# A change to a kernel

A Trainium2 kernel in Tile for eight cores. Each change is traced through the code before it is run; then its result is given, and at the end why.

## The inputs

From the reference program:

~~~python
D_MODEL = 1024
BATCH = 1
SEQ = 1024
DEPTH = 1
CHUNK = 64
CONV_DIM = 512
CONV_WIDTH = 31
SB_HEADS = 8
SB_HEAD_DIM = 64
SB_DIM = SB_HEADS * SB_HEAD_DIM
Q_BLOCK = 128
N_BRANCH = 2
PEER_HEADS = 8
PEER_KEY_DIM = 256
PEER_HALF = PEER_KEY_DIM // 2
N_KEYS = 128
N_EXPERTS = N_KEYS * N_KEYS
PEER_TOPK = 16
TOKEN_BLOCK = 128
LN_EPS = 1e-5
DEEPNORM_ALPHA = (2.0 * DEPTH) ** 0.25
DEEPNORM_BETA = (8.0 * DEPTH) ** -0.25
COL_CONV = 0
COL_Q = COL_CONV + 2 * CONV_DIM
COL_K = COL_Q + SB_DIM
COL_V = COL_K + SB_DIM
COL_GATE = COL_V + SB_DIM
IN_COLS = COL_GATE + N_BRANCH * D_MODEL
kernel_name = "hybrid_conv_stickbreak_peer_deepnorm"
_drawn_inputs = setup_float32
def setup_float32(seed: int = 0) -> dict:
    key = jax.random.key(0)
    ks = jax.random.split(key, 24)
    L, D = DEPTH, D_MODEL
    f32 = jnp.float32
    nrm = lambda k, shape, s: jax.random.normal(k, shape, f32) * s
    x = jax.random.normal(ks[0], (BATCH, SEQ, D), f32)
    w_in = nrm(ks[1], (L, D, IN_COLS), D ** -0.5)
    col_scale = jnp.ones((IN_COLS,), f32).at[COL_V:COL_GATE].set(DEEPNORM_BETA)
    w_in = w_in * col_scale
    b_in = nrm(ks[2], (L, IN_COLS), 0.02)
    conv_w_dw = nrm(ks[3], (L, CONV_WIDTH, CONV_DIM), CONV_WIDTH ** -0.5)
    conv_b_dw = nrm(ks[4], (L, CONV_DIM), 0.02)
    conv_ln_g = 1.0 + nrm(ks[5], (L, CONV_DIM), 0.02)
    conv_ln_b = nrm(ks[6], (L, CONV_DIM), 0.02)
    conv_w_pw2 = nrm(ks[7], (L, CONV_DIM, D), DEEPNORM_BETA * CONV_DIM ** -0.5)
    conv_b_pw2 = nrm(ks[8], (L, D), 0.02)
    sb_w_o = nrm(ks[9], (L, SB_DIM, D), DEEPNORM_BETA * SB_DIM ** -0.5)
    w_out = nrm(ks[10], (L, D, D), DEEPNORM_BETA * D ** -0.5)
    b_out = nrm(ks[11], (L, D), 0.02)
    ln1_g = 1.0 + nrm(ks[12], (L, D), 0.02)
    ln1_b = nrm(ks[13], (L, D), 0.02)
    peer_w_q = nrm(ks[14], (L, D, PEER_HEADS * PEER_KEY_DIM), D ** -0.5)
    peer_keys_1 = nrm(ks[15], (L, PEER_HEADS, N_KEYS, PEER_HALF), PEER_HALF ** -0.5)
    peer_keys_2 = nrm(ks[16], (L, PEER_HEADS, N_KEYS, PEER_HALF), PEER_HALF ** -0.5)
    peer_u = nrm(ks[17], (L, N_EXPERTS, D), D ** -0.5)
    peer_v = nrm(ks[18], (L, N_EXPERTS, D), DEEPNORM_BETA)
    ln2_g = 1.0 + nrm(ks[19], (L, D), 0.02)
    ln2_b = nrm(ks[20], (L, D), 0.02)
    return {"x": x, "w_in": w_in, "b_in": b_in,
            "conv_w_dw": conv_w_dw, "conv_b_dw": conv_b_dw,
            "conv_ln_g": conv_ln_g, "conv_ln_b": conv_ln_b,
            "conv_w_pw2": conv_w_pw2, "conv_b_pw2": conv_b_pw2,
            "sb_w_o": sb_w_o, "w_out": w_out, "b_out": b_out,
            "ln1_g": ln1_g, "ln1_b": ln1_b,
            "peer_w_q": peer_w_q, "peer_keys_1": peer_keys_1, "peer_keys_2": peer_keys_2,
            "peer_u": peer_u, "peer_v": peer_v,
            "ln2_g": ln2_g, "ln2_b": ln2_b}
def setup_float32(seed=0):
    import zlib
    import numpy as np
    out = dict(_drawn_inputs(seed))
    spreads = {}
    factors = {'b_in': 3.204,
     'conv_b_dw': 3.484,
     'conv_ln_g': 4.199,
     'conv_ln_b': 4.323,
     'conv_b_pw2': 2.834,
     'ln2_g': 2.836,
     'ln2_b': 2.949}
    for name, (base, spread) in spreads.items():
        noise = np.random.default_rng([zlib.crc32(name.encode()), seed]).standard_normal(out[name].shape)
        drawn = base * np.exp(spread * noise) if base else spread * noise
        out[name] = __import__('jax').numpy.asarray(drawn.astype(out[name].dtype))
    for name, factor in factors.items():
        out[name] = (out[name] * factor).astype(out[name].dtype)
    return out
def setup_inputs():
    return {k: jnp.asarray(v).astype(jnp.bfloat16) for k, v in setup_float32(0).items()}
~~~

## The kernel

This version passes the check below. Parts that the changes do not touch are left out, as marked.

~~~python
import concourse.bass as bass
from concourse import mybir
from concourse.masks import make_identity
from concourse.kernels.custom_comms.mesh import (
    tile_mesh_allgather_device,
    tile_mesh_alltoall_device,
)
BF = mybir.dt.bfloat16
F32 = mybir.dt.float32
I32 = mybir.dt.int32
ALU = mybir.AluOpType
AF = mybir.ActivationFunctionType
GROUPS = [list(range(8))]
ALPHA = 2.0 ** 0.25
EPS = 1e-5
KB = 1024
CORES = ("core_a", "core_b", "hbm")
def input_shard_spec():
    return {
        "conv_w_dw": (None, None, CORES),
        "conv_b_dw": (None, CORES),
        "peer_u": (None, CORES, None),
        "peer_v": (None, CORES, None),
    }
def kernel(tc, ins, outs):
# ... lines 26 to 30 left out
    arena = tc.alloc_tile_pool(name="arena", bufs=1)
    cst = tc.alloc_tile_pool(name="cst", bufs=1)
    pp = tc.alloc_tile_pool(name="pp", bufs=1, space=bass.MemoryType.PSUM)
    def at(shape, dt, off, name):
        return arena.tile(shape, dt, name=name, offset=off)
    def ps_g(name="pg"):
        return pp.tile([128, 512], F32, name=name, tag="g", bufs=2)
    def ps_o(name="po"):
        return pp.tile([128, 512], F32, name=name, tag="o", bufs=2)
    def ps_z(name="pz"):
        return pp.tile([128, 512], F32, name=name, tag="z", bufs=2)
    def ps_a(name):
        return pp.tile([128, 512], F32, name=name, tag="a", bufs=1)
    def ps_t(shape, name="pt", tag="t"):
        return pp.tile(shape, BF, name=name, tag=tag, bufs={"t": 1, "a": 1, "o": 2, "g": 2}[tag])
    class Region:
        def __init__(self, base, limit):
            self.off, self.limit, self.map = base, limit, {}
        def tile(self, shape, dt, name, bufs=1):
            if name not in self.map:
                n = mybir.dt.size(dt)
                for d in shape[1:]:
                    n *= d
                n = (n + 31) // 32 * 32
                self.map[name] = self.off
                self.off += n * bufs
                assert self.off <= self.limit, (name, self.off / KB)
            return arena.tile(shape, dt, name=name, tag=name, offset=self.map[name], bufs=bufs)
    RA = Region(120 * KB, 157 * KB)
    RT = Region(136 * KB, 157 * KB)
    RR = Region(136 * KB, 157 * KB)
    RP = Region(157 * KB, 165 * KB)
    RB = Region(165 * KB, 190 * KB)
    RS = Region(96 * KB, 120 * KB)
    UT = at([128, 8, 2048], BF, 0, "UT")
    for nm, n in (("fA1", 2048), ("fB1", 2048), ("fD1", 2048), ("h11", 2048)):
# ... lines 67 to 74 left out
    wc = RA.tile([128, 8, 320], BF, name="wc")
    hT2 = RA.tile([128, 1056], BF, name="hT2")
# ... lines 77 to 86 left out
    rows = cst.tile([65, 2048], BF, name="rows")
    nc.vector.memset(rows[:], 0.0)
    for dup in range(2):
        nc.gpsimd.dma_start(out=rows[64:65, 320 + 64 * dup:384 + 64 * dup], in_=ins["conv_b_dw"][:, :])
    nc.gpsimd.dma_start(out=rows[64:65, 448:704], in_=ins["b_in"][:, bass.ds(pid * 256 + 2560, 256)])
    nc.gpsimd.dma_start(out=rows[32:33, 0:1024], in_=ins["conv_b_pw2"][:, :])
    RE = Region(148 * KB + 512, 157 * KB)
    borow = RE.tile([1, 1024], BF, name="borow")
    nc.gpsimd.dma_start(out=borow[:], in_=ins["b_out"][:, :])
    e0 = cst.tile([65, 128], BF, name="e0")
    e1 = cst.tile([65, 64], BF, name="e1")
    e12 = cst.tile([65, 64], BF, name="e12")
    e2 = cst.tile([65, 512], BF, name="e2")
# ... lines 100 to 103 left out
    vecs = cst.tile([64, 128], BF, name="vecs")
    nc.vector.memset(vecs[:], 0.0)
    nc.sync.dma_start(out=rows[64:65, 0:320].rearrange("o (s c) -> o s c", s=5), in_=ins["b_in"][:, 0:2560].rearrange("o (s c) -> o s c", s=5)[:, :, bass.ds(pid * 64, 64)])
    nc.sync.dma_start(out=vecs[0:8, :], in_=ins["ln1_g"][0].rearrange("(k p) -> k p", p=128))
    nc.sync.dma_start(out=vecs[8:16, :], in_=ins["ln1_b"][0].rearrange("(k p) -> k p", p=128))
    nc.sync.dma_start(out=vecs[16:24, 0:64], in_=ins["conv_ln_g"][0].rearrange("(k p) -> k p", p=64))
    nc.sync.dma_start(out=vecs[24:32, 0:64], in_=ins["conv_ln_b"][0].rearrange("(k p) -> k p", p=64))
    nc.sync.dma_start(out=vecs[32:63, 0:64], in_=ins["conv_w_dw"][0])
    for n in range(4, 8):
        nc.sync.dma_start(out=xsb[:, n, :], in_=xr[:, n, :])
    xo = at([128, 1024], BF, 112 * KB, "xo")
    for c in range(2):
        nc.sync.dma_start(out=xo[64 * c:64 * c + 64, :], in_=x[bass.ds(pid * 64 + 512 * c, 64), :])
    warm = cst.tile([128, 1], F32, name="warm")
    nc.gpsimd.memset(warm[:], 0.0)
    nc.scalar.activation(out=warm[:], in_=warm[:], func=AF.Sigmoid)
    bulk_dmas = []
    def bulk(dst, src, after=None):
        d = nc.sync.dma_start(out=dst, in_=src)
        bulk_dmas.append(d)
        if after is not None:
            tc.add_manual_dep(
                d.ins, after.ins.name,
                mybir.DependencyInfo(mybir.DependencyClass.Sync, mybir.DependencyReason.DATA), reason="after an exchange")
        if len(bulk_dmas) > 2:
            tc.add_manual_dep(
                d.ins, bulk_dmas[-3].ins.name,
                mybir.DependencyInfo(mybir.DependencyClass.Sync, mybir.DependencyReason.DATA), reason="bulk load pacing")
    def behind(inst, prev):
        tc.add_manual_dep(
            inst.ins, prev.ins.name,
            mybir.DependencyInfo(mybir.DependencyClass.NoSync, mybir.DependencyReason.DATA), reason="issue order")
    def load_proj_w():
        for br, src in ((1, ins["sb_w_o"][0]), (0, ins["conv_w_pw2"][0])):
            sr = src.rearrange("(k p) n -> p k n", p=128)
            for hf in range(2):
                bulk(wpo[br][:, 2 * hf:2 * hf + 2, :], sr[:, 2 * hf:2 * hf + 2, :])
        wor = ins["w_out"][0].rearrange("(k p) n -> p k n", p=128)
        for hf in range(4):
            bulk(wout[:, 2 * hf:2 * hf + 2, :], wor[:, 2 * hf:2 * hf + 2, :])
    def load_wq(ks):
        sr = ins["peer_w_q"][0].rearrange("(k p) c -> p k c", p=128)
        for k in ks:
            bulk(wq[k][:], sr[:, k], sst[5] if k == 4 else None)
    ur = ins["peer_u"][0].rearrange("(i p) d -> p i d", p=128)
    ident = cst.tile([128, 128], BF, name="ident")
    make_identity(nc, ident[:])
    maskneg = cst.tile([128, 128], BF, name="maskneg")
    nc.gpsimd.memset(maskneg[:], 0.0)
    nc.gpsimd.affine_select(out=maskneg[:], in_=maskneg[:], pattern=[[-1, 128]], compare_op=ALU.is_gt, fill=-1e30, base=0, channel_multiplier=1)
    iota_i = cst.tile([128, 128], I32, name="iota_i")
    nc.gpsimd.iota(iota_i[:], [[1, 128]], base=0, channel_multiplier=0)
    TCH = 8
    iota_r = cst.tile([128, 128, TCH], BF, name="iota_r")
    nc.gpsimd.iota(iota_r[:], [[1, 128], [0, TCH]], base=0, channel_multiplier=0, allow_small_or_imprecise_dtypes=True)
    ones_c = cst.tile([64, 64], BF, name="ones_c")
    nc.gpsimd.memset(ones_c[:], 1.0 / 512)
    ones_d = cst.tile([128, 128], BF, name="ones_d")
    nc.gpsimd.memset(ones_d[:], 1.0 / 1024)
    sel = cst.tile([128, 4, 64], BF, name="sel")
    nc.gpsimd.memset(sel[:], 0.0)
    def row_selectors():
        for m in range(4):
            nc.vector.tensor_copy(
                sel[:, m, 16 * m:16 * m + 16],
                ident[:].rearrange("p (r t) -> p t r", t=16)[:, :, 0],
            )
        for r in range(1, 8):
            for m in range(4):
                nc.vector.tensor_tensor(
                    out=sel[:, m, 16 * m:16 * m + 16], in0=sel[:, m, 16 * m:16 * m + 16],
                    in1=ident[:, 16 * r:16 * r + 16], op=ALU.add)
    vT = cst.tile([128, 64], F32, name="vT")
    vTb = cst.tile([128, 64], BF, name="vTb")
    cgh = cst.tile([64, 16], F32, name="cgh")
    dg = cst.tile([128, 16, 128], BF, name="dg")
    def vectors():
        pt = ps_t([128, 64])
        nc.tensor.transpose(out=pt[:], in_=vecs[:], identity=ident[0:64, 0:64])
        nc.vector.tensor_copy(vT[:], pt[:])
        nc.vector.tensor_copy(vTb[:], pt[:])
        nc.vector.tensor_scalar(out=cgh[:], in0=vT[0:64, 16:32], scalar1=0.5, scalar2=None, op0=ALU.mult)
        idb = ident[0:64, 0:64].unsqueeze(1)
        for pi, po, j0, j1, tap in ((0, 0, 0, 16, 32), (1, 0, 0, 15, 33), (0, 1, 1, 16, 33), (1, 1, 0, 16, 32)):
            n = j1 - j0
            nc.gpsimd.tensor_tensor(
                out=dg[64 * pi:64 * pi + 64, j0:j1, 64 * po:64 * po + 64], in0=idb.to_broadcast([64, n, 64]),
                in1=vTb[0:64, tap:tap + 2 * n - 1:2].unsqueeze(2).to_broadcast([64, n, 64]), op=ALU.mult)
    def xpose8(dst, src_fn, eng, tag="t"):
        p = ps_t([128, 8, 128], tag=tag)
        for k in range(8):
            nc.tensor.transpose(out=p[:, k, :], in_=src_fn(k), identity=ident[:])
        if eng == "v":
            nc.vector.tensor_copy(dst, p[:])
        else:
            nc.scalar.copy(dst, p[:])
    qT = RA.tile([64, 1024], BF, name="qT")
    kT = RA.tile([64, 1024], BF, name="kT")
    vS = at([128, 8, 64], BF, 164 * KB, "vS")
    nc.gpsimd.memset(dg[64:128, 15, 0:64], 0.0)
    nc.gpsimd.memset(dg[0:64, 0, 64:128], 0.0)
    nc.gpsimd.memset(hT2[:, 0:30], 0.0)
    nc.gpsimd.memset(hT2[:, 1052:1056], 0.0)
    comb = [RP.tile([128, 512], BF, name=f"comb{c}") for c in range(2)]
    P = [RA.tile([128, 1032], F32, f"P{i}") for i in range(2)]
    for i in range(2):
        nc.gpsimd.memset(P[i][:, 0:1], 1.0)
    def px(n, eng, tag):
        xpose8(xT[:, :, 128 * n:128 * n + 128], lambda k: xsb[:, n, 128 * k:128 * k + 128], eng, tag)
    def proj_qk(c):
        cs = slice(512 * c, 512 * c + 512)
        pq = ps_g("pqk")
        for k in range(8):
            nc.tensor.matmul(pq[:], lhsT=wc[:, k, 128:256], rhs=xT[:, k, cs], start=(k == 0), stop=False)
        nc.tensor.matmul(pq[:], lhsT=rows[:, 128:256], rhs=e2[:], start=False, stop=True)
        if c == 0:
            nc.vector.tensor_scalar(out=qT[:, cs], in0=pq[0:64, :], scalar1=0.125, scalar2=None, op0=ALU.mult)
        else:
            nc.scalar.mul(qT[:, cs], pq[0:64, :], 0.125)
        nc.scalar.copy(kT[:, cs], pq[64:128, :])
    def proj_v(c):
        pv = ps_g("pv")
        for b in range(4):
            o = pv[:, 64 * b:64 * b + 64]
            for k in range(8):
                nc.tensor.matmul(o, lhsT=xT[:, k, 512 * c + 128 * b:512 * c + 128 * b + 128], rhs=wc[:, k, 256:320], start=(k == 0), stop=False)
            nc.tensor.matmul(o, lhsT=e2[:, 0:128], rhs=rows[:, 256:320], start=False, stop=True)
        (nc.scalar.copy if c else nc.vector.tensor_copy)(vS[:, 4 * c:4 * c + 4, :], pv[:, 0:256].rearrange("p (b d) -> p b d", b=4))
    glu = {}
    def proj_glu(c):
        cs = slice(512 * c, 512 * c + 512)
        pa = ps_g("pag")
        for k in range(8):
            nc.tensor.matmul(pa[:], lhsT=wc[:, k, 0:128], rhs=xT[:, k, cs], start=(k == 0), stop=False)
        nc.tensor.matmul(pa[:], lhsT=rows[:, 0:128], rhs=e2[:], start=False, stop=True)
        glu[c] = pa,
    def glu_gate(c):
        pa, = glu[c]
        sg = RA.tile([128, 512], F32, name="att", bufs=2)[0:64]
        nc.scalar.activation(out=sg[:], in_=pa[64:128, :], func=AF.Sigmoid)
        glu[c] = pa, sg
    def glu_mul(c):
        pa, sg = glu[c]
        nc.vector.tensor_tensor(out=hT2[0:64, 30 + 512 * c:542 + 512 * c], in0=pa[0:64, :], in1=sg[:], op=ALU.mult)
        nc.vector.tensor_tensor(out=hT2[64:128, 29 + 512 * c:541 + 512 * c], in0=pa[0:64, :], in1=sg[:], op=ALU.mult)
    cst_ = {}
    def conv(c, j0, j1):
        if j0 == 0:
            cst_[c] = ps_g("pconv")[:, 0:256]
        pc = cst_[c]
        for j in range(j0, j1):
            o = 512 * c + 2 * j
            nc.tensor.matmul(pc, lhsT=dg[:, j, :], rhs=hT2[:, o:o + 511:2], start=(j == 0), stop=False)
        if j1 == 16:
            nc.tensor.matmul(pc, lhsT=rows[:, 320:448], rhs=e2[:, 0:256], start=False, stop=True)
            for par in range(2):
                nc.scalar.copy(comb[c][0:64, par:512:2], pc[64 * par:64 * par + 64, :])
    ast = {}
    sst = {}
    def Z(qb):
        n = 128 * (qb + 1)
        a_rev = RA.tile([128, 1024], F32, "a_rev", bufs=2)
        lq = qT[:, 128 * qb:128 * qb + 128]
        for s in range(0, n, 512):
# ... lines 268 to 271 left out
            if last:
                nc.tensor.matmul(z[:, w - 128:w], lhsT=ident[:], rhs=maskneg[:], start=False, stop=True)
            nc.scalar.activation(out=a_rev[:, n - s - w:n - s][:, ::-1], in_=z[:, 0:w], func=AF.Sigmoid, scale=-1.0)
        ast[qb] = a_rev
    def S(qb):
        n, a_rev = 128 * (qb + 1), ast[qb]
        Pt = P[qb % 2]
        sst[qb] = nc.vector.tensor_tensor_scan(out=Pt[:, 1:n + 1], data0=a_rev[:, 0:n], data1=a_rev[:, 0:n], initial=1.0, op0=ALU.mult, op1=ALU.bypass)
        att = RA.tile([128, 1024], BF, name="att", bufs=2)
        nc.vector.tensor_tensor(out=att[:, 0:n][:, ::-1], in0=Pt[:, 0:n], in1=Pt[:, 1:n + 1], op=ALU.subtract)
        ast[qb] = att
    def T(qb):
        att = ast[qb]
        pt = ps_t([128, 8, 128], "patt", "a" if qb < 4 or qb % 2 else "t")
        for b in range(qb + 1):
            nc.tensor.transpose(out=pt[:, b, :], in_=att[:, 128 * b:128 * b + 128], identity=ident[:])
        attT = RA.tile([128, 8, 128], BF, name="attT", bufs=2)
        nc.scalar.copy(attT[:, 0:qb + 1, :], pt[:, 0:qb + 1, :])
        ast[qb] = attT
    def O(qb):
        c, qo, attT = qb // 4, 128 * (qb % 4), ast[qb]
        po = ps_o("po") if c else ps_a("po")
        for b in range(qb + 1):
            nc.tensor.matmul(po[64:128, 0:128], lhsT=vS[:, b, :], rhs=attT[:, b, :], start=(b == 0), stop=(b == qb))
        nc.scalar.copy(comb[c][64:128, qo:qo + 128], po[64:128, 0:128])
    recv = [RP.tile([128, 8, 64], BF, name=f"recv{c}") for c in range(2)]
    def a2a1(c):
        tile_mesh_alltoall_device(tc, recv[c][:], comb[c][:].rearrange("p (s t) -> p s t", s=8), replica_groups=GROUPS)
    xTo = RB.tile([128, 8, 128], BF, name="xTo")
    gT = [RB.tile([128, 8, 2, 64], BF, name=f"gT{c}") for c in range(2)]
    def own_x():
        xpose8(xTo[:], lambda k: xo[:, 128 * k:128 * k + 128], "a", "o")
    def gates(c, mm):
        pg = ps_g("pgate")
        for k in range(8):
            nc.tensor.matmul(pg[:], lhsT=wgc[:, k, 128 * mm:128 * mm + 128], rhs=xT[:, k, 512 * c:512 * c + 512], start=(k == 0), stop=False)
        nc.tensor.matmul(pg[:], lhsT=rows[:, 448 + 128 * mm:576 + 128 * mm], rhs=e2[:], start=False, stop=True)
        nc.scalar.activation(out=gsend[c][:, :, mm, :], in_=pg[:].rearrange("p (s t) -> p s t", s=8), func=AF.Sigmoid)
    def a2a_gates(c):
        tile_mesh_alltoall_device(
            tc, gT[c][:].rearrange("p r m t -> p r (m t)"), gsend[c][:].rearrange("p s m t -> p s (m t)"), replica_groups=GROUPS)
    keysT = cst.tile([128, 16, 128], BF, name="keysT")
    kst = []
    def load_keys():
        kraw = at([128, 8, 2, 128], BF, 128 * KB, "kraw")[:]
        bulk(kraw[:, :, 0, :], ins["peer_keys_1"][0].rearrange("h k d -> k h d"))
        bulk(kraw[:, :, 1, :], ins["peer_keys_2"][0].rearrange("h k d -> k h d"))
        kst.append(kraw)
    def keys(q):
        kraw = kst[0]
        xpose8(keysT[:, 8 * q:8 * q + 8, :], lambda k: kraw[:, 4 * q + k // 2, k % 2, :], "a", "tg"[q])
    ust = {}
    def load_u(qs):
        for q in qs:
            t = at([128, 4, 1024], BF, (96, 104, 112, 96)[q] * KB, f"u{q}")[:]
            for hf in range(2):
                bulk(t[:, 2 * hf:2 * hf + 2, :], ur[:, 4 * q + 2 * hf:4 * q + 2 * hf + 2, :])
            ust[q] = t
    def U(i, eng, tag):
        xpose8(UT[:, :, 128 * i:128 * i + 128], lambda k: ust[i // 4][:, i % 4, 128 * k:128 * k + 128], eng, tag)
    rsR = {"c": RB, "1": RB, "2": RR}
    def rsqrt(v, shape, tag, between=()):
        y = rsR[tag].tile(shape, F32, name="rs_y" + tag)
        t = rsR[tag].tile(shape, F32, name="rs_t" + tag)
        between = list(between)
        def fill():
            if between:
                between.pop(0)()
        yi = y[:].bitcast(I32)
        nc.vector.tensor_scalar(out=yi, in0=v.bitcast(I32), scalar1=1, scalar2=None, op0=ALU.arith_shift_right)
        fill()
        nc.vector.tensor_scalar(out=yi, in0=yi, scalar1=-1.0, scalar2=float(0x5F3759DF), op0=ALU.mult, op1=ALU.add)
        fill()
        for _ in range(2):
# ... lines 346 to 348 left out
            fill()
            nc.vector.scalar_tensor_tensor(out=y[:], in0=t[:], scalar=1.5, in1=y[:], op0=ALU.add, op1=ALU.mult)
        return y
    def rsqrt1(y, t, v, nvh, between=()):
        between = list(between)
        def fill():
            if between:
                between.pop(0)()
        yi = y.bitcast(I32)
        nc.vector.tensor_scalar(out=yi, in0=v.bitcast(I32), scalar1=1, scalar2=None, op0=ALU.arith_shift_right)
        fill()
        nc.vector.tensor_scalar(out=yi, in0=yi, scalar1=-1.0, scalar2=float(0x5F3759DF), op0=ALU.mult, op1=ALU.add)
        fill()
        for _ in range(2):
            nc.vector.scalar_tensor_tensor(out=t, in0=y, scalar=nvh, in1=y, op0=ALU.mult, op1=ALU.mult)
            fill()
            nc.vector.scalar_tensor_tensor(out=y, in0=t, scalar=1.5, in1=y, op0=ALU.add, op1=ALU.mult)
            fill()
    def bc(ap, n):
        return ap.unsqueeze(1).to_broadcast([ap.shape[0], n, ap.shape[1]])
    def bcl(ap, n):
        return ap.unsqueeze(2).to_broadcast([ap.shape[0], ap.shape[1], n])
    x1hi = [RP.tile([128, 8, 64], BF, name=f"x1hi{c}") for c in range(2)]
    x1lo = [RP.tile([128, 8, 64], BF, name=f"x1lo{c}") for c in range(2)]
    zkeep = {}
    bst = {}
    class Half:
        def __init__(self, c):
            self.c = c
            self.cs = slice(64 * c, 64 * c + 64)
        def f(self, x):
            return RB.tile([128, 8, 64], F32, name=f"f{x}{self.c}")
        def h(self):
            return RB.tile([128, 8, 64], BF, name=f"h1{self.c}", bufs=2)
        def mean_c(self):
            hc = recv[self.c][0:64, :, :]
            pm = ps_o("pm")
            for r in range(8):
                nc.tensor.matmul(pm[0:64, 0:64], lhsT=ones_c[:], rhs=hc[:, r, :], start=(r == 0), stop=(r == 7))
            self.zc = self.f("A")[0:64]
            nc.vector.tensor_tensor(out=self.zc[:], in0=hc, in1=bc(pm[0:64, 0:64], 8), op=ALU.subtract)
            self.sq = self.h()[0:64]
            nc.vector.tensor_tensor(out=self.sq[:], in0=self.zc[:], in1=self.zc[:], op=ALU.mult)
        def var_c(self):
            pv = ps_o("pvar")
            for r in range(8):
                nc.tensor.matmul(pv[0:64, 0:64], lhsT=ones_c[:], rhs=self.sq[:, r, :], start=(r == 0), stop=(r == 7))
            var = RB.tile([64, 64], F32, name="varc")
            nc.vector.tensor_scalar(out=var[:], in0=pv[0:64, 0:64], scalar1=EPS, scalar2=None, op0=ALU.add)
            rs = rsqrt(var[:], [64, 64], "c")
            zc = self.zc
            nc.vector.tensor_tensor(out=zc[:], in0=zc[:], in1=bc(rs[:], 8), op=ALU.mult)
            nc.vector.tensor_tensor(out=zc[:], in0=zc[:], in1=bcl(cgh[:, 0:8], 64), op=ALU.mult)
            nc.vector.tensor_tensor(out=zc[:], in0=zc[:], in1=bcl(cgh[:, 8:16], 64), op=ALU.add)
        def silu(self):
            zc = self.zc
            th = self.f("B")[0:64]
            nc.scalar.activation(out=th[:], in_=zc[:], func=AF.Tanh)
            self.sc = self.h()[:, 0:4, :]
            for par in range(2):
                nc.vector.scalar_tensor_tensor(
                    out=self.sc[64 * par:64 * par + 64], in0=th[:, par:8:2, :], scalar=1.0, in1=zc[:, par:8:2, :], op0=ALU.add, op1=ALU.mult)
        def heads(self):
            self.ao = RB.tile([128, 4, 64], BF, name=f"ao{self.c}")
            for par in range(2):
                nc.scalar.copy(self.ao[64 * par:64 * par + 64], recv[self.c][64:128, par:8:2, :])
        def py(self, br):
            p = ps_o("py")
            src = self.ao if br else self.sc
            for m in range(8):
                o = p[:, 64 * m:64 * m + 64]
                if br == 0:
                    nc.tensor.matmul(o, lhsT=rows[:, 128 * m:128 * m + 128], rhs=e1[:], start=True, stop=False)
                for k in range(4):
                    nc.tensor.matmul(o, lhsT=wpo[br][:, k, 128 * m:128 * m + 128], rhs=src[:, k, :], start=(br == 1 and k == 0), stop=(k == 3))
            self.p = p
        def gated(self, br):
            t = self.f("D" if br else "A")
            nc.vector.scalar_tensor_tensor(
                out=t[:], in0=self.p[:].rearrange("p (m t) -> p m t", m=8), scalar=1.0 / ALPHA,
                in1=gT[self.c][:, 4 * br:4 * br + 4].rearrange("p r m t -> p (r m) t"), op0=ALU.mult, op1=ALU.mult)
            if br:
                self.t2 = t
            else:
                self.pre = self.h()
                nc.vector.tensor_tensor(out=self.pre[:], in0=t[:], in1=self.t2[:], op=ALU.add)
        def residual(self):
            self.pz = ps_o("pzz")
            for m in range(8):
                o = self.pz[:, 64 * m:64 * m + 64]
                nc.tensor.matmul(o, lhsT=ident[:], rhs=xTo[:, m, self.cs], start=(m == 0), stop=False)
                nc.tensor.matmul(o, lhsT=rows[:, 1024 + 128 * m:1152 + 128 * m], rhs=e12[:], start=False, stop=False)
        def mix(self):
            for m in range(8):
                o = self.pz[:, 64 * m:64 * m + 64]
                for k in range(8):
                    nc.tensor.matmul(o, lhsT=wout[:, k, 128 * m:128 * m + 128], rhs=self.pre[:, k, :], start=False, stop=(m == 7 and k == 7))
            self.pz3 = self.pz[:].rearrange("p (m t) -> p m t", m=8)
            self.zb = self.h()
            nc.scalar.copy(self.zb[:], self.pz3)
        def mean_1(self):
            pm = ps_o("pm1")
            for m in range(8):
                nc.tensor.matmul(pm[:, 0:64], lhsT=ones_d[:], rhs=self.zb[:, m, :], start=(m == 0), stop=(m == 7))
            mean = RB.tile([128, 64], F32, name="mean1")
            nc.vector.tensor_copy(mean[:], pm[:, 0:64])
            self.z1 = self.f("A")
            nc.vector.tensor_tensor(out=self.z1[:], in0=self.pz3, in1=bc(mean[:], 8), op=ALU.subtract)
            self.sq1 = self.h()
            nc.vector.tensor_tensor(out=self.sq1[:], in0=self.z1[:], in1=self.z1[:], op=ALU.mult)
        def var_1(self):
            z1 = self.z1
            pv = ps_o("pv1")
            for m in range(8):
                nc.tensor.matmul(pv[:, 0:64], lhsT=ones_d[:], rhs=self.sq1[:, m, :], start=(m == 0), stop=(m == 7))
            var = RB.tile([128, 64], F32, name="var1")
            nc.vector.tensor_scalar(out=var[:], in0=pv[:, 0:64], scalar1=EPS / ALPHA ** 2, scalar2=None, op0=ALU.add)
            rs = rsqrt(var[:], [128, 64], "1")
            nc.vector.tensor_tensor(out=z1[:], in0=z1[:], in1=bc(rs[:], 8), op=ALU.mult)
            nc.vector.tensor_tensor(out=z1[:], in0=z1[:], in1=bcl(vT[:, 0:8], 64), op=ALU.mult)
            nc.vector.tensor_tensor(out=x1hi[self.c][:], in0=z1[:], in1=bcl(vT[:, 8:16], 64), op=ALU.add)
            zkeep[self.c] = z1
    def residual_lo(c):
        z1 = zkeep[c]
        lo = nc.vector.tensor_tensor(out=z1[:], in0=z1[:], in1=bcl(vT[:, 8:16], 64), op=ALU.add)
        behind(lo, sst[7])
        nc.vector.tensor_tensor(out=x1lo[c][:], in0=z1[:], in1=x1hi[c][:], op=ALU.subtract)
    x1all = [at([128, 8, 512], BF, (120 + 8 * c) * KB, f"x1all{c}") for c in range(2)]
    def ag_x1(c):
        tile_mesh_allgather_device(tc, x1all[c][:], x1hi[c][:].rearrange("p k t -> p (k t)"), "R p f -> S p R f", replica_groups=GROUPS)
    wq = [at([128, 2048], BF, (32 + 4 * k) * KB, f"wq{k}") for k in range(8)]
    NC_ = 50
    tst = {}
    def topk_q(c):
        qTb = RT.tile([128, 16, 64], BF, name="qTb")
        qTl = RT.tile([128, 16, 64], BF, name="qTl")
        for hf in range(2):
# ... lines 486 to 490 left out
            pq3 = pq[:].rearrange("p (m t) -> p m t", m=8)
            nc.scalar.copy(qTb[:, 8 * hf:8 * hf + 8, :], pq3)
            nc.vector.tensor_tensor(out=qTl[:, 8 * hf:8 * hf + 8, :], in0=pq3, in1=qTb[:, 8 * hf:8 * hf + 8, :], op=ALU.subtract)
        tst[c] = qTb, qTl, [None, None]
    def topk_scores(c, s):
        qTb, qTl, v = tst[c]
        ps = ps_a("psc")
        for h in range(8):
            hg, hl = h // 4, h % 4
            nc.tensor.matmul(ps[64 * hg:64 * hg + 64, 128 * hl:128 * hl + 128], lhsT=qTb[:, 2 * h + s, :], rhs=keysT[:, 2 * h + s, :], start=True, stop=False)
            nc.tensor.matmul(ps[64 * hg:64 * hg + 64, 128 * hl:128 * hl + 128], lhsT=qTl[:, 2 * h + s, :], rhs=keysT[:, 2 * h + s, :], start=False, stop=True)
        pk = RT.tile([128, 4, 128], F32, name="pk")
        nc.vector.scalar_tensor_tensor(
            out=pk[:].bitcast(I32), in0=ps[:].bitcast(I32).rearrange("p (h k) -> p h k", h=4), scalar=-128,
            in1=iota_i[:].unsqueeze(1).to_broadcast([128, 4, 128]), op0=ALU.bitwise_and, op1=ALU.bitwise_or)
        vv = RT.tile([128, 4, 16], F32, name=f"vv{s}")
        for hl in range(4):
            tmp = RT.tile([128, 128], F32, name="tmpk", bufs=2)
# ... lines 509 to 512 left out
    def topk_rest(c):
        v = tst[c][2]
        ii = RT.tile([128, 2, 4, 16], I32, name="ii")
        fi = RT.tile([128, 2, 4, 16], F32, name="fi")
        for s in range(2):
            nc.vector.tensor_scalar(out=ii[:, s], in0=v[s][:].bitcast(I32), scalar1=127, scalar2=None, op0=ALU.bitwise_and)
            nc.vector.tensor_scalar(out=fi[:, s], in0=ii[:, s], scalar1=float(131072 if s == 0 else 1024), scalar2=None, op0=ALU.mult)
        cs = RT.tile([128, 4, NC_], F32, name="cs")
        ci = RT.tile([128, 4, NC_], F32, name="ci")
        o = 0
        for r in range(9):
            n = 16 // (r + 1) if r < 8 else 8
            for eng, dst, a, b in ((nc.vector, cs, v[0][:], v[1][:]), (nc.vector, ci, fi[:, 0], fi[:, 1])):
                if r < 8:
                    i0, i1 = a[:, :, r:r + 1].to_broadcast([128, 4, n]), b[:, :, 0:n]
                else:
                    i0, i1 = a[:, :, 8:16], b[:, :, 0:1].to_broadcast([128, 4, 8])
                eng.tensor_tensor(out=dst[:, :, o:o + n], in0=i0, in1=i1, op=ALU.add)
            o += n
        assert o == NC_
        def top16(dst, src, low):
            for hl in range(4):
                tmp = RT.tile([128, NC_], F32, name="tmpc", bufs=2)
                nc.vector.max(out=dst[:, hl, 0:8], in_=src[:, hl, :])
                nc.vector.match_replace(out=tmp[:], in_to_replace=dst[:, hl, 0:8], in_values=src[:, hl, :], imm_value=low)
                nc.vector.max(out=dst[:, hl, 8:16], in_=tmp[:])
        m16 = RT.tile([128, 4, 16], F32, name="m16")
        top16(m16, cs, -3e38)
        d = RT.tile([128, 4, NC_], F32, name="dd")
        nc.vector.tensor_tensor(out=d[:], in0=cs[:], in1=m16[:, :, 0:1].to_broadcast([128, 4, NC_]), op=ALU.subtract)
        nc.scalar.activation(out=d[:], in_=d[:], func=AF.Exp)
        nc.vector.tensor_scalar(out=d[:], in0=d[:], scalar1=1023.0, scalar2=8388608.0, op0=ALU.mult, op1=ALU.add)
        nc.vector.scalar_tensor_tensor(out=d[:], in0=d[:], scalar=8388608.0, in1=ci[:], op0=ALU.subtract, op1=ALU.add)
        mk = RT.tile([128, 4, NC_], F32, name="mk")
        nc.vector.tensor_tensor(out=mk[:], in0=cs[:], in1=m16[:, :, 15:16].to_broadcast([128, 4, NC_]), op=ALU.is_ge)
        nc.vector.tensor_tensor(out=d[:], in0=d[:], in1=mk[:], op=ALU.mult)
        k16 = RT.tile([128, 4, 16], F32, name="k16")
        top16(k16, d, -1.0)
        ki = RT.tile([128, 64], I32, name="ki")
        nc.vector.tensor_copy(ki[:], k16[:].rearrange("p h r -> p (h r)"))
        dec = RT.tile([128, 3, 64], I32, name="dec")
        nc.vector.tensor_scalar(out=dec[:, 0], in0=ki[:], scalar1=17, scalar2=None, op0=ALU.arith_shift_right)
        nc.vector.tensor_scalar(out=dec[:, 1], in0=ki[:], scalar1=10, scalar2=127, op0=ALU.arith_shift_right, op1=ALU.bitwise_and)
        nc.vector.tensor_scalar(out=dec[:, 2], in0=ki[:], scalar1=1023, scalar2=None, op0=ALU.bitwise_and)
        sel3 = RT.tile([128, 3, 64], BF, name="sel3")
        nc.vector.tensor_copy(sel3[:, 0:2], dec[:, 0:2])
        gf = RT.tile([128, 4, 16], F32, name="gf")
        nc.vector.tensor_copy(gf[:].rearrange("p h r -> p (h r)"), dec[:, 2])
        gs = RT.tile([128, 4], F32, name="gs")
        nc.vector.reduce_sum(out=gs[:], in_=gf[:], axis=mybir.AxisListType.X)
        nc.vector.reciprocal(out=gs[:], in_=gs[:])
        nc.vector.tensor_tensor(out=sel3[:, 2].rearrange("p (h r) -> p h r", h=4), in0=gf[:], in1=bcl(gs[:], 16), op=ALU.mult)
        pt = ps_t([128, 3, 64], "psel")
        for a in range(3):
            for hg in range(2):
                rws = slice(64 * hg, 64 * hg + 64)
                nc.tensor.transpose(out=pt[rws, a, :], in_=sel3[rws, a, :], identity=ident[rws, rws])
        idxT = RT.tile([128, 3, 64], BF, name="idxT", bufs=2)
        nc.scalar.copy(idxT[:], pt[:])
        return idxT
    def topk(c):
        topk_q(c)
        topk_scores(c, 0)
        topk_scores(c, 1)
        return topk_rest(c)
    GTs = [at([128, 8, 1024], BF, 32 * KB, f"GT{c}") for c in range(2)]
    Gsb = [at([128, 128, 64], BF, 48 * KB, f"Gsb{c}") for c in range(2)]
    RO = Region(112 * KB, 120 * KB)
    def build_g(c, idxT):
        for t0 in range(0, 64, TCH):
            ohs = []
            for a in range(2):
                oh = RO.tile([128, 128, TCH], BF, name=f"oh{a}", bufs=2)
# ... lines 586 to 589 left out
            for u in range(0, TCH, 4):
                pg = ps_g("pG")
                for t in range(4):
                    nc.tensor.matmul(pg[:, 128 * t:128 * t + 128], lhsT=ohs[1][:, :, u + t], rhs=ohs[0][:, :, u + t], start=True, stop=True)
                nc.scalar.copy(Gsb[c][:, :, t0 + u:t0 + u + 4].rearrange("p i t -> p t i"), pg[:].rearrange("p (t i) -> p t i", t=4))
    def a2a_g(c):
        tile_mesh_alltoall_device(tc, GTs[c][:], Gsb[c][:].rearrange("p (s i) t -> p s (i t)", s=8), replica_groups=GROUPS)
    act = [[at([128, 8, 512], BF, b * KB, f"act{b}") for b in bs] for bs in ((104, 96), (165, 173))]
    def mm1(c, units=range(16)):
        for i in units:
            pa = ps_z("pmm1")
            for k in range(8):
                nc.tensor.matmul(pa[:], lhsT=UT[:, k, 128 * i:128 * i + 128], rhs=x1all[c][:, :, 64 * k:64 * k + 64], start=(k == 0), stop=(k == 7))
            nc.scalar.activation(
                out=act[c][i // 8][:, i % 8, :].rearrange("p (m r t) -> p r m t", m=4, r=8),
                in_=pa[:].rearrange("p (r m t) -> p r m t", r=8, m=4), func=AF.Gelu)
    def ga(c):
        for i in range(16):
            a = act[c][i // 8][:, i % 8, :].rearrange("p (m r t) -> p m r t", m=4, r=8)
            g = GTs[c][:, :, 64 * i:64 * i + 64].rearrange("p r (m t) -> p m r t", m=4)
            (nc.gpsimd if i % 4 == 3 else nc.vector).tensor_tensor(out=a, in0=a, in1=g, op=ALU.mult)
    V = at([128, 16, 1024], BF, 64 * KB, "V")
    def load_v():
        vr = ins["peer_v"][0].rearrange("(i p) d -> p i d", p=128)
        for q in range(4):
            bulk(V[:, 4 * q:4 * q + 4, :], vr[:, 4 * q:4 * q + 4, :])
    redr = {}
    def mm2(c, ms=range(4), hook=None):
        for m in ms:
            red = RR.tile([128, 1024], BF, name="red", bufs=2)
            for hf in range(2):
# ... lines 621 to 632 left out
                if hf == 0:
                    nc.scalar.mul(red[:, 0:512], po[:], 1.0 / ALPHA)
                    if hook is not None:
                        hook()
                else:
                    nc.scalar.mul(red[:, 512:768], po[:, 0:256], 1.0 / ALPHA)
                    nc.vector.tensor_scalar(out=red[:, 768:1024], in0=po[:, 256:512], scalar1=1.0 / ALPHA, scalar2=None, op0=ALU.mult)
            rr = RR.tile([128, 1024], BF, name="rr", bufs=4)
            tile_mesh_alltoall_device(tc, rr[:], red[:], "R (S p) f -> S (R p) f", {"p": 16}, replica_groups=GROUPS)
            redr[c, m] = rr
    g2 = at([64, 1024], BF, 157 * KB, "g2")
    b2 = at([64, 1024], BF, 159 * KB, "b2")
    def load_ln2():
        nc.sync.dma_start(out=g2[:], in_=ins["ln2_g"][0:1, :].to_broadcast([64, 1024]))
        nc.sync.dma_start(out=b2[:], in_=ins["ln2_b"][0:1, :].to_broadcast([64, 1024]))
    class Final:
        def __init__(self, c, m0, m1, base, ps=ps_o):
            self.ps = ps
            self.a = c, m0, m1, base
            self.n, self.t0 = 16 * (m1 - m0), 16 * m0
        def rows_of_x1(self):
            c, m0, m1, _ = self.a
            n, t0 = self.n, self.t0
            self.f = [self.ps("fin") for _ in range(2)]
            for hf in range(2):
                o = self.f[hf]
                for kk in range(4):
                    for part in (x1hi, x1lo):
                        nc.tensor.matmul(o[0:n, 128 * kk:128 * kk + 128], lhsT=part[c][:, 4 * hf + kk, t0:t0 + n], rhs=ident[:], start=(kk == 0 and part is x1hi), stop=False)
        def sums(self):
            c, m0, m1, _ = self.a
            n, t0 = self.n, self.t0
            self.st = RR.tile([64, 2, 6], F32, name="st", bufs=2)
            for hf in range(2):
                o = self.f[hf]
                for m in range(m0, m1):
                    nc.tensor.matmul(o[0:n, :], lhsT=sel[:, m, t0:t0 + n], rhs=redr[c, m][:, 512 * hf:512 * hf + 512], start=False, stop=(m == m1 - 1))
                nc.vector.bn_stats(out=self.st[0:n, hf, :], in_=o[0:n, :])
        def norm(self):
            c, m0, m1, base = self.a
            n, t0, st, f = self.n, self.t0, self.st, self.f
            mv = RR.tile([64, 2], F32, name="mv", bufs=2)
            nc.vector.bn_aggr(out=mv[0:n], in_=st[0:n])
            y = RR.tile([64, 1024], F32, name="y")
            yb = RR.tile([64, 1024], BF, name="yb", bufs=2)
            def centre(q):
                cols = slice(256 * q, 256 * q + 256)
                nc.vector.scalar_tensor_tensor(
                    out=y[0:n, cols], in0=f[q // 2][0:n, 256 * (q % 2):256 * (q % 2) + 256], scalar=mv[0:n, 0:1],
                    in1=g2[0:n, cols], op0=ALU.subtract, op1=ALU.mult)
            w = RR.tile([64, 4], F32, name="rsw", bufs=2)[0:n]
            nc.vector.tensor_scalar(out=w[:, 0:1], in0=mv[0:n, 1:2], scalar1=EPS / ALPHA ** 2, scalar2=None, op0=ALU.add)
            nc.vector.tensor_scalar(out=w[:, 1:2], in0=mv[0:n, 1:2], scalar1=EPS / ALPHA ** 2, scalar2=-0.5, op0=ALU.add, op1=ALU.mult)
            rs = w[:, 2:3]
            rsqrt1(rs, w[:, 3:4], w[:, 0:1], w[:, 1:2], [lambda q=q: centre(q) for q in range(4)])
            nc.vector.scalar_tensor_tensor(out=yb[0:n], in0=y[0:n], scalar=rs, in1=b2[0:n], op0=ALU.mult, op1=ALU.add)
            self.yb = yb
        def gather(self):
            c, m0, m1, base = self.a
            n, t0, yb = self.n, self.t0, self.yb
            oall = at([n, 8, 1024], BF, base * KB, f"oall{c}{m0}")
            tile_mesh_allgather_device(tc, oall[:], yb[0:n], "R p f -> S p R f", replica_groups=GROUPS)
            q = 8 * 16 // n if n > 16 else 8
            for r in range(0, 8, q):
                dst = out[0, 512 * c:512 * c + 512, :].rearrange("(r t) d -> t r d", t=64)[t0:t0 + n, r:r + q, :]
                nc.sync.dma_start(out=dst, in_=oall[:, r:r + q, :])
    class FinalLast:
        def __init__(self):
            B = 40 * KB
            self.xz = [at([128, 8, 64], BF, B + 1024 * i, f"xz{i}") for i in range(2)]
            self.gb = [at([64, 256], BF, B + 2048 + 512 * i, f"gb{i}") for i in range(2)]
            self.avg = at([64, 64], F32, B + 3072, "avg")
            for xz, part in zip(self.xz, (x1hi, x1lo)):
                nc.vector.memset(xz[:], 0.0)
                for q in range(4):
                    nc.scalar.copy(xz[:, 2 * q:2 * q + 2, 16 * q:16 * q + 16], part[1][:, 2 * q:2 * q + 2, 48:64])
            for t, nm in zip(self.gb, ("ln2_g", "ln2_b")):
                for q in range(4):
                    nc.sync.dma_start(out=t[16 * q:16 * q + 16, :], in_=ins[nm][0:1, 256 * q:256 * q + 256].to_broadcast([16, 256]))
            a = self.avg
            nc.vector.tensor_scalar(out=a[:, 0:16], in0=ident[0:64, 0:16], scalar1=0.25, scalar2=None, op0=ALU.mult)
            for q in range(1, 4):
                nc.vector.scalar_tensor_tensor(out=a[:, 0:16], in0=ident[0:64, 16 * q:16 * q + 16], scalar=0.25, in1=a[:, 0:16], op0=ALU.mult, op1=ALU.add)
            for q in range(1, 4):
                nc.vector.tensor_copy(a[:, 16 * q:16 * q + 16], a[:, 0:16])
        def rows_of_x1(self):
            self.f = ps_g("fin")[0:64, 0:256]
            for kk in range(8):
                for xz in self.xz:
                    nc.tensor.matmul(self.f[:, 128 * (kk % 2):128 * (kk % 2) + 128], lhsT=xz[:, kk, :], rhs=ident[:], start=(kk == 0 and xz is self.xz[0]), stop=False)
        def sums(self):
            for q in range(4):
                nc.tensor.matmul(self.f, lhsT=sel[:, q, :], rhs=redr[1, 3][:, 256 * q:256 * q + 256], start=False, stop=(q == 3))
        def norm(self):
            st = RR.tile([64, 2, 6], F32, name="st", bufs=2)[:, 0]
            mv = RR.tile([64, 2], F32, name="mv", bufs=2)
            w = RR.tile([64, 8], F32, name="wl")
            nc.vector.bn_stats(out=st, in_=self.f)
            nc.vector.bn_aggr(out=mv[:], in_=st)
            nc.vector.scalar_tensor_tensor(out=mv[:, 1:2], in0=mv[:, 0:1], scalar=mv[:, 0:1], in1=mv[:, 1:2], op0=ALU.mult, op1=ALU.add)
            pm = ps_o("pml")[0:64, 0:2]
            nc.tensor.matmul(pm, lhsT=self.avg[:], rhs=mv[:], start=True, stop=True)
            m, nv, v, nvh, rs, t = (w[:, i:i + 1] for i in (0, 2, 3, 4, 5, 6))
            nc.vector.tensor_copy(w[:, 0:2], pm)
            nc.vector.scalar_tensor_tensor(out=nv, in0=m, scalar=m, in1=w[:, 1:2], op0=ALU.mult, op1=ALU.subtract)
            y = RR.tile([64, 1024], F32, name="y")[:, 0:256]
            nc.vector.tensor_scalar(out=v, in0=nv, scalar1=-1.0, scalar2=EPS / ALPHA ** 2, op0=ALU.mult, op1=ALU.add)
            nc.vector.tensor_scalar(out=nvh, in0=nv, scalar1=-EPS / ALPHA ** 2, scalar2=0.5, op0=ALU.add, op1=ALU.mult)
            def centre():
                nc.vector.scalar_tensor_tensor(out=y, in0=self.f, scalar=m, in1=self.gb[0][:], op0=ALU.subtract, op1=ALU.mult)
            rsqrt1(rs, t, v, nvh, [centre])
            self.yb = RR.tile([64, 1024], BF, name="yb", bufs=2)[:, 0:256]
            nc.vector.scalar_tensor_tensor(out=self.yb, in0=y, scalar=rs, in1=self.gb[1][:], op0=ALU.mult, op1=ALU.add)
        def gather(self):
            oall = at([64, 8, 256], BF, 32 * KB, "oall_last")
            tile_mesh_allgather_device(tc, oall[:], self.yb, "R p f -> S p R f", replica_groups=GROUPS)
            dst = out[0, 512:1024, :].rearrange("(r t) (q d) -> q t r d", t=64, q=4)
            for q in range(4):
                (nc.sync, nc.scalar)[q % 2].dma_start(out=dst[q, 48:64], in_=oall[16 * q:16 * q + 16])
    def final(c, m0, m1, base):
        f = Final(c, m0, m1, base)
        f.rows_of_x1()
        f.sums()
        f.norm()
        f.gather()
    def b_out_rows():
        boaf = RE.tile([1, 1024], F32, name="boaf")
        boh = RE.tile([1, 1024], BF, name="boh")
        nc.vector.tensor_scalar(out=boaf[:], in0=borow[:], scalar1=1.0 / ALPHA, scalar2=None, op0=ALU.mult)
        nc.vector.tensor_copy(boh[:], boaf[:])
        nc.vector.tensor_copy(rows[32:33, 1024:2048], boh[:])
        nc.vector.tensor_tensor(out=rows[64:65, 1024:2048], in0=boaf[:], in1=boh[:], op=ALU.subtract)
    load_proj_w()
    b0, b1 = Half(0), Half(1)
    ET = mybir.EngineType
    with tc.manual_schedule(engines={ET.PE, ET.Activation, ET.DVE}):
        for n in range(4):
            px(n, "va"[n % 2], "oto"[n % 3])
        b_out_rows()
        proj_qk(0)
        vectors()
        proj_v(0)
        Z(0)
        S(0)
        Z(1)
        S(1)
        proj_glu(0)
        glu_gate(0)
        glu_mul(0)
        T(0)
        px(4, "v", "t")
        Z(2)
        S(2)
        O(0)
        own_x()
        T(1)
        Z(3)
        S(3)
        O(1)
        gates(0, 0)
        T(2)
        row_selectors()
        conv(0, 0, 8)
        O(2)
# ... lines 797 to 916 left out
        def hook_a():
            fa.rows_of_x1()
            fa.sums()
            fa.norm()
        def hook_b():
            fb.rows_of_x1()
            fb.sums()
            fb.norm()
            fc.rows_of_x1()
# ... lines 926 to 935 left out
~~~

## The check

Each version is built for the chip and then run in the instruction-level simulator with its race detector on. The run must end, and the outputs must be finite and agree with the reference within bounds. A version can fail by a data race, a semaphore race, a deadlock, NaN or inf, wrong values, a read of memory that it has not written, or a refusal by the build. The simulator fills memory that was never written with NaN and refuses most reads of bytes that still belong to an earlier tile. Tile gives a tile its slot at its first write; tiles of one tag take their slots in the order in which the code first writes them, while other ready work may be reordered; a deadlock over slots is found when the kernel is built.

## Change 1, to the kernel above

~~~diff
--- before.py
+++ after.py
@@ -705,16 +705,19 @@
             for xz, part in zip(self.xz, (x1hi, x1lo)):
                 nc.vector.memset(xz[:], 0.0)
                 for q in range(4):
-                    nc.scalar.copy(xz[:, 2 * q:2 * q + 2, 16 * q:16 * q + 16], part[1][:, 2 * q:2 * q + 2, 48:64])
+                    nc.scalar.copy(xz[:, 2 * q:2 * q + 2, q:64:4], part[1][:, 2 * q:2 * q + 2, 48:64])
             for t, nm in zip(self.gb, ("ln2_g", "ln2_b")):
-                for q in range(4):
-                    nc.sync.dma_start(out=t[16 * q:16 * q + 16, :], in_=ins[nm][0:1, 256 * q:256 * q + 256].to_broadcast([16, 256]))
-            a = self.avg
-            nc.vector.tensor_scalar(out=a[:, 0:16], in0=ident[0:64, 0:16], scalar1=0.25, scalar2=None, op0=ALU.mult)
-            for q in range(1, 4):
-                nc.vector.scalar_tensor_tensor(out=a[:, 0:16], in0=ident[0:64, 16 * q:16 * q + 16], scalar=0.25, in1=a[:, 0:16], op0=ALU.mult, op1=ALU.add)
-            for q in range(1, 4):
-                nc.vector.tensor_copy(a[:, 16 * q:16 * q + 16], a[:, 0:16])
+                nc.sync.dma_start(
+                    out=t[:].rearrange("(t q) d -> t q d", q=4),
+                    in_=ins[nm].rearrange("o (q d) -> o q d", q=4).to_broadcast([16, 4, 256]))
+            a16 = at([64, 16], F32, B + 3328, "a16")
+            nc.vector.reduce_sum(out=a16[:], in_=ident[0:64, 0:64].rearrange("p (t q) -> p t q", q=4), axis=mybir.AxisListType.X)
+            nc.vector.tensor_scalar(
+                out=self.avg[:].rearrange("p (t q) -> p t q", q=4), in0=bcl(a16[:], 4), scalar1=0.25, scalar2=None, op0=ALU.mult)
+            self.sq = at([128, 4, 64], BF, B + 3584, "sq")
+            nc.vector.memset(self.sq[:], 0.0)
+            for q in range(4):
+                nc.vector.tensor_copy(self.sq[:, q, q:64:4], sel[:, 0, 0:16])
         def rows_of_x1(self):
             self.f = ps_g("fin")[0:64, 0:256]
             for kk in range(8):
@@ -722,7 +725,7 @@
                     nc.tensor.matmul(self.f[:, 128 * (kk % 2):128 * (kk % 2) + 128], lhsT=xz[:, kk, :], rhs=ident[:], start=(kk == 0 and xz is self.xz[0]), stop=False)
         def sums(self):
             for q in range(4):
-                nc.tensor.matmul(self.f, lhsT=sel[:, q, :], rhs=redr[1, 3][:, 256 * q:256 * q + 256], start=False, stop=(q == 3))
+                nc.tensor.matmul(self.f, lhsT=self.sq[:, q, :], rhs=redr[1, 3][:, 256 * q:256 * q + 256], start=False, stop=(q == 3))
         def norm(self):
             st = RR.tile([64, 2, 6], F32, name="st", bufs=2)[:, 0]
             mv = RR.tile([64, 2], F32, name="mv", bufs=2)
@@ -746,9 +749,8 @@
         def gather(self):
             oall = at([64, 8, 256], BF, 32 * KB, "oall_last")
             tile_mesh_allgather_device(tc, oall[:], self.yb, "R p f -> S p R f", replica_groups=GROUPS)
-            dst = out[0, 512:1024, :].rearrange("(r t) (q d) -> q t r d", t=64, q=4)
-            for q in range(4):
-                (nc.sync, nc.scalar)[q % 2].dma_start(out=dst[q, 48:64], in_=oall[16 * q:16 * q + 16])
+            dst = out[0, 512:1024, :].rearrange("(r t) (q d) -> (t q) r d", t=64, q=4)
+            nc.sync.dma_start(out=dst[192:256], in_=oall[:])
     def final(c, m0, m1, base):
         f = Final(c, m0, m1, base)
         f.rows_of_x1()
~~~

### Trace

**Step 1, the hunks in order.**
- Hunk 1a: the `xz` copies write columns `q:64:4` instead of `16q:16q+16`.
- Hunk 1b: eight `gb` loads become two, with `t[:]` viewed as `(t q) d -> t q d` and a broadcast `[16, 4, 256]` source.
- Hunk 1c: `avg` is built from a new F32 tile `a16` at B+3328.
- Hunk 1d: a new BF tile `sq` at B+3584 is zeroed, then filled from `sel[:, 0, 0:16]`.
- Hunk 2: `sums` uses `self.sq[:, q, :]` as the stationary operand.
- Hunk 3: four output DMAs on two queues become one on SP, with `(t q) r d` on the DRAM side.

**Step 2, space.** B is 40 KB = 40960. `xz` takes 8*64*2 = 1024 bytes each, so B+0 to B+2048. `gb` takes 512 each, up to B+3072. `avg` is 64*4 = 256 bytes, up to B+3328. `a16` is 16*4 = 64 bytes, up to B+3392. `sq` is 4*64*2 = 512 bytes, from B+3584 to B+4096, which is 44 KB. None of these overlap. `oall_last` covers 32 KB to 36 KB. All new bytes lie inside GT1 (32 to 48 KB), as the old `avg` did. The bases of the other finals' gathers are in left-out lines, so an overlap above 43.25 KB cannot be examined. Tile tracks overlapping tiles, and the neighbouring `avg` write already needs the earlier GT tile finished.

**Step 3, `xz`.** For q=0 the columns are 0, 4, ..., 60; for q=1 they are 1, ..., 61; for q=3 they are 3, ..., 63. Each is 16 columns, so the output is `[128, 2, 16]`, and the source `[:, 2q:2q+2, 48:64]` is `[128, 2, 16]`. Row j of `self.f` is therefore j = 4t+q, holding feature block q of token 48+t. For kk=5 the block is q=2 and the output columns are 128 to 255, hence features 640 to 767, which is the right half of block 2. Columns that are not copied hold zero from `memset(xz[:], 0.0)`.

**Step 4, `gb` contents.** `ins[nm]` is `[1, 1024]`; the view is `[1, 4, 256]`, broadcast over 16. Element (t, q, d) is g[256q+d], aimed at row 4t+q. Row 0 gets block 0, row 5 gets block 1 and row 63 gets block 3. This matches Step 3.

**Step 5, `gb` addressing.** Question: does the SBUF-side view reach the partitions? Its pattern is [4 rows, 16], [1 row, 4], [1, 256], so a non-leading dim steps a whole partition. The Trainium skill's DMA page warns that such a pattern builds and can mis-address, because the partition comes from dim 0 only. Taken literally, q=1 would land 512 bytes later in the same partition: `gb[0]` would spill into `gb[1]` and `avg`, leaving rows 1 to 3 unwritten.

Against that, the page's example, `(k p) f -> p k f`, is a permuted split that cannot be joined. Here 4 rows = 4 times 1 row, so the first two dims are exactly the 64 consecutive rows, and only the DRAM side needs three dims. Whether the pattern is joined before issue is not printed. A simulator that resolves the pattern by flat `partition * row + element` also reaches row 4t+q. This place stays open as the main risk; the printed lines establish the intended bytes, not the lowering.

**Step 6, `a16` and `avg`.** `ident[0:64, 0:64]` viewed `[64, 16, 4]` and summed on X gives 1 where p//4 == t. The output is F32, so there is no low-precision accumulation. `bcl(a16[:], 4)` is `[64, 16, 4]`, so avg[p, 4t+q] = 0.25 when p//4 == t. Column 0 averages rows 0 to 3, column 63 averages rows 60 to 63. All 64 columns are written. Both operands are in SBUF and start at partition 0. The read of `a16` follows its write through a tracked tile dependency, for which Tile places the semaphore.

**Step 7, `sq`.** `row_selectors` makes `sel[:, 0, 0:16]` equal to ident columns 0:16 plus each 16r slice, so sel[p, 0, j] = 1 if p%16 == j. It is called early in the printed schedule. The copy puts that into `sq[:, q, q:64:4]`, `[128, 16]` to `[128, 16]`. Using m=0 rather than m=3 changes nothing: `sel[:, 3, 48:64]` has the same values. In `sums`, q=0 adds into rows 0, 4, ..., 60 and q=3 into rows 3, ..., 63, each over the 16 rows of its class in `redr[1, 3]`. Other rows receive zero.

**Step 8, PSUM group.** The first matmul in `rows_of_x1` still has `start` at kk=0 on `xz[0]`, covering 64 partitions, so it clears the bank's bits over both quadrants. Later columns are overwritten once, then added. `sums` closes with q == 3. The matmul shape `[64, 256]` is unchanged, and both operands are BF.

**Step 9, `norm`.** `bn_stats` now yields one row per 4t+q; the `avg` matmul gives each row its token's mean and second moment. `gb` has the same row order, so centring and scaling agree. No other line depends on the old 16q+t order.

**Step 10, `gather`.** `oall[p, r, :]` is row p from rank r. The DRAM dims t (step 1024) and q (step 256) join exactly: 1024 = 4*256, so `(t q)` is a legal 256-long dim. `dst[192:256]` is t=48, q=0 through t=63, q=3, shape `[64, 8, 256]`, equal to `oall`. Row 192 pairs with p=0 (token 48, block 0), row 221 with p=29 (token 55, block 1), and row 255 with p=63. The SBUF side steps one partition in dim 0, so the warning of Step 5 does not apply. Every output element is written once.

**Step 11, removed waits and queue order.** The two ACT-queue stores go; the single SP store waits on the gather through `oall`. The extra DVE work precedes `sums`, and its readers are tracked by tile. No new pool tag with several slots appears, and `a16` and `sq` need the earlier GT tile finished just as `avg` already does, so likely no slot cycle is added.

**Step 12, forecast.** The row order 4t+q is applied consistently in `xz`, `sq`, `avg`, `gb` and `dst`. The riskiest new access is the `gb` load. What speaks for it is that `(t q)` is unpermuted, so it names the 64 consecutive rows of `t[:]`. If it were mis-addressed instead, unwritten `gb` rows would be read first in `centre`. A pass is the likelier outcome, with that reservation.

Verdict before the run: it passes the check (chance of passing: 66 in 100).

### Result

The version read memory that it had not written, or went out of bounds.

~~~text
concourse.bass_interp.WorkerFailure: Worker process crashed during simulation: 1 (exit code 1), 2 (exit code 1), 3 (exit code 1), 5 (exit code 1), 6 (exit code 1), 7 (exit code 1), 8 (exit code 1)
Worker 1 raised ValueError: gb0_3004: access pattern [[1024, 16], [1, 1024]] at element offset 0, with 2-byte elements, spans bytes [0, 2048) of each partition, counted from the tensor's first byte there, but the tensor's bytes there are [0, 512). On trn2 a run past the end does not wrap into the next partition: it lands on whatever is allocated after the tensor in the same one. Keep the access inside the tensor, or allocate one tensor that covers the whole range
(The other workers' errors are in this exception's `raised`, and on stderr.)
~~~

## Trying a fix

Step 5 found this fault. The step 1024 counts four 256-element rows; its q and d dims merged into [1, 1024], so each of 16 partitions spans 2048 bytes where `gb0` has 512. The repair must leave dim 0 as the only partition step, so each q needs its own DMA.

~~~diff
--- before.py
+++ after.py
@@ -708,7 +708,8 @@
                     nc.scalar.copy(xz[:, 2 * q:2 * q + 2, q:64:4], part[1][:, 2 * q:2 * q + 2, 48:64])
             for t, nm in zip(self.gb, ("ln2_g", "ln2_b")):
-                nc.sync.dma_start(
-                    out=t[:].rearrange("(t q) d -> t q d", q=4),
-                    in_=ins[nm].rearrange("o (q d) -> o q d", q=4).to_broadcast([16, 4, 256]))
+                for q in range(4):
+                    nc.sync.dma_start(
+                        out=t[:].rearrange("(t q) d -> t q d", q=4)[:, q, :],
+                        in_=ins[nm][0:1, 256 * q:256 * q + 256].to_broadcast([16, 256]))
             a16 = at([64, 16], F32, B + 3328, "a16")
             nc.vector.reduce_sum(out=a16[:], in_=ident[0:64, 0:64].rearrange("p (t q) -> p t q", q=4), axis=mybir.AxisListType.X)
~~~

Each destination is now [[1024, 16], [1, 256]] at element offset 256q: 16 partitions, 512 bytes each, inside `gb0` or `gb1`. The four DMAs cover all 64 rows and keep the 4t+q order. The remaining risks are a refusal of a partition step of four rows in dim 0, and a left-out tile over the new bytes at B+3328 to B+4096. Neither looks likely, and the later arithmetic was traced as consistent, so a pass is expected. Chance of passing: 85 in 100.

The patched version passed the check.

The run confirms that with one DMA per q the `gb` loads fit and that the printed rest of the change holds in the simulator; the patched version was not run on a chip. The patch cures the fault and gives up the merge of eight `gb` loads into two. "each q needs its own DMA" is too strong: any split without a later partition step would do. Step 5 raised the fault but left it open; the forecast's tile over B+3328 was a guess at left-out lines.

## Why change 1 failed

The rule comes from the Trainium skill's DMA page: only dim 0 of an SBUF-side pattern selects partitions, and every later step runs along the same partition. Before the change, `t[16 * q:16 * q + 16, :]` stepped one row in dim 0 and had only the 256-element run after it, so no load could leave its row.

A chip would be harmed, by the DMA page's measurements on trn2. By the offsets, `gb[0]`'s 1536 surplus bytes would cover `gb[1]`, `avg`, `a16` and all of `sq` in the partitions written, and only 16 of its 64 rows would be loaded (not run).

The trace in hindsight. Step 5 found the place, worked out that q=1 would land 512 bytes later in the same partition, and then set the result aside. It argued that "the first two dims are exactly the 64 consecutive rows" and weighed a flat `partition * row + element` reading, which the chip does not use. Joining was left open and then counted on: the code hands over `[16, 4, 256]`, and in the message t stays a dim of its own, `[1024, 16]`, not joined with q. The dims that could join were q and d. The DMA page's row on non-leading dims that step whole partitions exempts only a destination walked through a DGE shape register, not an unpermuted split. Step 5's spill onto `gb[1]` and `avg` was short: it reaches `a16` and `sq` too, and the rows left unwritten are not only 1 to 3 but the 48 that are no multiple of four. Step 7 miscounts without effect on the verdict: `sel[p, 0, j]` is 1 where p%16 == j, so each class holds 8 of the 128 rows of `redr[1, 3]`, not 16.

Step 12 repeated the same argument. It also expected a mis-addressed load to show first as a read of unwritten rows in `centre`; the message instead refuses the load's own access pattern.

To carry over. When a change merges several loads into SBUF, or stores from it, into one DMA, write out the SBUF side's step per dim: if any dim after the first steps one or more whole rows, compare the bytes spanned per partition with the tile's row, even where the dims would name consecutive partitions.
